# A change to a kernel

A Trainium2 kernel in raw Bass. Each change is traced through the code before it is run; then its result is given, and at the end why.

## The inputs

From the reference program:

~~~python
D_MODEL = 1024
BATCH = 1
SEQ = 2048
DEPTH = 1
MIX_WIDTH = D_MODEL
CONV_WIDTH = MIX_WIDTH // 2
CONV_GROUPS = 8
CONV_K = 3
GMLP_WIDTH = MIX_WIDTH - CONV_WIDTH
GMLP_HEADS = 8
GMLP_HEAD_DIM = GMLP_WIDTH // GMLP_HEADS
CHUNK = 128
IN_COLS = 3 * CONV_WIDTH + 2 * GMLP_WIDTH
MEM_LEN = 256
XA_HEADS = 4
XA_HEAD_DIM = D_MODEL // XA_HEADS
N_GROUPS = 4
EXPERTS_PER_GROUP = 8
N_EXPERTS = N_GROUPS * EXPERTS_PER_GROUP
TOP_K = 2
D_EXPERT = D_MODEL // 2
MOE_BLOCK = 128
EPS = 1e-6
kernel_name = "hymba_conv_gmlp_hmoe_layer"
_drawn_inputs = setup_inputs
def setup_inputs(seed: int = 0) -> dict:
    key = jax.random.key(seed)
    ks = jax.random.split(key, 32)
    f32 = jnp.float32
    def nrm(k, shape, fan_in):
        return jax.random.normal(k, shape, f32) * (fan_in ** -0.5)
    def gain(k, shape):
        return 1.0 + 0.01 * jax.random.normal(k, shape, f32)
    L = DEPTH
    return {
        "x": jax.random.normal(ks[0], (BATCH, SEQ, D_MODEL), f32),
        "mem": jax.random.normal(ks[1], (BATCH, MEM_LEN, D_MODEL), f32),
        "g_mix": gain(ks[2], (L, D_MODEL)),
        "w_in": nrm(ks[3], (L, D_MODEL, IN_COLS), D_MODEL),
        "conv_w": nrm(ks[4], (L, CONV_K, CONV_WIDTH), CONV_K),
        "g_v": gain(ks[5], (L, GMLP_WIDTH)),
        "w_s": nrm(ks[6], (L, GMLP_HEADS, CHUNK, CHUNK), CHUNK),
        "b_s": gain(ks[7], (L, GMLP_HEADS, CHUNK)),
        "g_out_conv": gain(ks[8], (L, CONV_WIDTH)),
        "g_out_gmlp": gain(ks[9], (L, GMLP_WIDTH)),
        "w_out": nrm(ks[10], (L, MIX_WIDTH, D_MODEL), MIX_WIDTH),
        "g_xattn": gain(ks[11], (L, D_MODEL)),
        "g_mem": gain(ks[12], (L, D_MODEL)),
        "w_q": nrm(ks[13], (L, D_MODEL, D_MODEL), D_MODEL),
        "w_k": nrm(ks[14], (L, D_MODEL, D_MODEL), D_MODEL),
        "w_v": nrm(ks[15], (L, D_MODEL, D_MODEL), D_MODEL),
        "w_o": nrm(ks[16], (L, D_MODEL, D_MODEL), D_MODEL),
        "g_ffn": gain(ks[17], (L, D_MODEL)),
        "w_grp": nrm(ks[18], (L, D_MODEL, N_GROUPS), D_MODEL),
        "b_grp": 0.01 * jax.random.normal(ks[19], (L, N_GROUPS), f32),
        "w_rt": nrm(ks[20], (L, D_MODEL, N_EXPERTS), D_MODEL),
        "b_rt": 0.01 * jax.random.normal(ks[21], (L, N_EXPERTS), f32),
        "w_gate": nrm(ks[22], (L, N_EXPERTS, D_MODEL, D_EXPERT), D_MODEL),
        "w_up": nrm(ks[23], (L, N_EXPERTS, D_MODEL, D_EXPERT), D_MODEL),
        "w_down": nrm(ks[24], (L, N_EXPERTS, D_EXPERT, D_MODEL), D_EXPERT),
        "g_final": gain(ks[25], (D_MODEL,)),
    }
def setup_inputs(seed=0):
    import zlib
    import numpy as np
    out = dict(_drawn_inputs(seed))
    spreads = {}
    factors = {'g_mix': 3.029,
     'g_v': 8.0,
     'b_s': 5.682,
     'g_out_conv': 5.056,
     'g_out_gmlp': 4.956,
     'g_xattn': 8.0,
     'g_mem': 8.0,
     'g_ffn': 3.985,
     'b_grp': 5.406,
     'b_rt': 7.5,
     'g_final': 5.612}
    for name, (base, spread) in spreads.items():
        noise = np.random.default_rng([zlib.crc32(name.encode()), seed]).standard_normal(out[name].shape)
        drawn = base * np.exp(spread * noise) if base else spread * noise
        out[name] = __import__('jax').numpy.asarray(drawn.astype(out[name].dtype))
    for name, factor in factors.items():
        out[name] = (out[name] * factor).astype(out[name].dtype)
    return out
~~~

## The kernel

This version passes the check below. Parts that the changes do not touch are left out, as marked.

~~~python
from contextlib import ExitStack
import concourse.bass as bass
import concourse.mybir as mybir
import numpy as np
F32 = mybir.dt.float32
F32R = mybir.dt.float32r
BF16 = mybir.dt.bfloat16
I32 = mybir.dt.int32
U32 = mybir.dt.uint32
ALU = mybir.AluOpType
ACT = mybir.ActivationFunctionType
AX = mybir.AxisListType
P = 128
D = 1024
KD = D // P
SEQ = 2048
# ... lines 17 to 19 left out
HEADS = 8
# ... lines 21 to 23 left out
MEM = 256
XHEADS = 4
XDIM = D // XHEADS
GROUPS = 4
PER_GROUP = 8
EXPERTS = GROUPS * PER_GROUP
DE = 512
# ... lines 31 to 35 left out
SLOTS = SEQ * 2 // SLOT + EXPERTS - 1
# ... lines 37 to 43 left out
GAIN_ROWS = at
# ... lines 45 to 57 left out
    waits = [(semaphore, snap(engine, value)) for semaphore, value in waits]
    for semaphore, value in waits:
# ... lines 60 to 65 left out
class Kept:
    def __init__(self, nc, ctx):
# ... lines 68 to 70 left out
        self.cols = sb("gain_cols", [P, GAIN_ROWS])
        self.logits = sb("logits", [P, TILES, GROUPS + EXPERTS])
        self.bias = sb("router_bias", [P, GROUPS + EXPERTS])
# ... lines 74 to 82 left out
def setup(nc, keep, ins):
    with ExitStack() as ctx:
        rows = ctx.enter_context(nc.sbuf_tensor("gain_rows", [GAIN_ROWS, P], F32))
# ... lines 86 to 94 left out
        def _(sp):
            for name in COLS:
# ... lines 97 to 99 left out
                sp.dma_start(rows[COLS[name]:COLS[name] + n, :], src).then_inc(loaded, 16)
            sp.dma_start(keep.bias[:, 0:GROUPS], ins["b_grp"].broadcast_to((P, GROUPS))).then_inc(bias_in, 16)
            sp.dma_start(keep.bias[:, GROUPS:], ins["b_rt"].broadcast_to((P, EXPERTS))).then_inc(bias_in, 16)
# ... lines 103 to 111 left out
        def _(pe):
            pe.wait_ge(loaded, 16 * len(COLS))
            pe.wait_ge(ident_ready, 1)
            pe.transpose(ps[:, 0:GAIN_ROWS], rows[:], keep.ident[0:GAIN_ROWS, 0:GAIN_ROWS]).then_inc(turned, 1)
        @block.vector
        def _(dve):
            dve.wait_ge(turned, 1)
            dve.tensor_copy(keep.cols[:], ps[:, 0:GAIN_ROWS]).then_inc(kept, 1)
def mixer(nc, keep, ins, x1):
    UNITS = 4 + 4 * 4
# ... lines 122 to 124 left out
    col = lambda name, k: keep.cols[:, COLS[name] + k:COLS[name] + k + 1]
    with ExitStack() as ctx:
# ... lines 127 to 160 left out
        half = sb("neg_half", [P, HEADS])
        wo_in, wo_hi_done, wo_lo_done = sem("wo_in"), sem("wo_hi_done"), sem("wo_lo_done")
        raw_in = [sem(f"w_raw_in{b}") for b in range(2)]
# ... lines 164 to 196 left out
        def _(sp):
            def load_x(tiles, t):
                row = snap(sp, (tiles + t) * P)
                sp.wait_ge(xT_ps, tiles + t + 1)
                sp.dma_start(xin[:, t % 2], x[0, bass.ds(row, P), :]).then_inc(x_in[t % 2], 16)
            def load_unit(units, u):
                sp.wait_ge(hi_done, units + (u + 1))
                sp.wait_ge(lo_done, units + (u + 1))
                sp.dma_start(as_unit(w_raw, u), unit_source(u)).then_inc(raw_in[u % 2], 16)
            def step(i, last):
                units = snap(sp, i * UNITS)
                units_next = snap(sp, i * UNITS + UNITS)
                tiles = snap(sp, i * ST)
                tiles_next = snap(sp, i * ST + ST)
                for u in range(2, UNITS):
# ... lines 212 to 222 left out
                for t in range(ST):
                    row = snap(sp, (tiles + t) * P)
                    sp.dma_start(xres[:], x[0, bass.ds(row, P), :]).then_inc(res_in, 16)
# ... lines 226 to 233 left out
                    sp.dma_start(x1[bass.ds(row, P), :], xres[:]).then_inc(x1_out, 16)
# ... lines 235 to 249 left out
        def _(pool):
            def inverse_root(ss, out, n, ready, ms, done, k, ahead=0):
# ... lines 252 to 254 left out
                pool.tensor_tensor(out, out, half[:, 0:out.shape[-1]], ALU.pow).then_inc(done, 1)
# ... lines 256 to 286 left out
            pool.memset(half[:], -0.5).then_inc(pool_const, 1)
# ... lines 288 to 298 left out
        def _(act):
            def split_raw(out, uses16, u, k):
                act.wait_ge(raw_in[u % 2], uses16)
# ... lines 302 to 320 left out
            def step(i, last):
                units = snap(act, i * UNITS)
                units_next = snap(act, i * UNITS + UNITS)
                uses = snap(act, i * (UNITS * 8))
                uses_next = snap(act, i * (UNITS * 8) + UNITS * 8)
# ... lines 326 to 330 left out
                used = snap(act, i * UNITS + 2)
                for u in range(UNITS):
                    g, which = divmod(u - 4, 4)
                    if u + 2 < UNITS:
# ... lines 335 to 385 left out
        def _(dve):
# ... lines 387 to 396 left out
            def turn_x(tiles, t):
                dve.wait_ge(hT_hi_done, tiles + (t + 2))
                cols = slice(t * P, (t + 1) * P)
                dve.tensor_tensor(hT_lo[:, :, cols], bank[:, 2:4, :].rearrange("p b (k n) -> p (b k) n", n=P),
                                  f32(hT_hi[:, :, cols]), ALU.subtract).then_inc(hT_lo_done, 1)
# ... lines 402 to 404 left out
            def step(i, last):
                units = snap(dve, i * UNITS)
                units_next = snap(dve, i * UNITS + UNITS)
                used = snap(dve, i * UNITS + 2)
# ... lines 409 to 412 left out
                for u in range(UNITS):
                    g, which = divmod(u - 4, 4)
                    if u + 2 < UNITS:
# ... lines 416 to 521 left out
        def _(pe):
# ... lines 523 to 530 left out
            def step(i, last):
                units = snap(pe, i * UNITS)
# ... lines 533 to 539 left out
                for u in range(UNITS):
# ... lines 541 to 544 left out
                    if u < 4:
                        for kk in range(2):
                            for t in range(ST):
                                k, cols = 2 * u + kk, slice(t * P, (t + 1) * P)
                                mm = product(pe, bank[:, t], hT_hi[:, k, cols], hT_lo[:, k, cols],
# ... lines 550 to 570 left out
                def out_part(t, part):
                    cols = slice(t * P, (t + 1) * P)
# ... lines 573 to 575 left out
                    for c in range(4 * part, 4 * part + 4):
                        for n_half in range(2):
                            w = slice(n_half * 512, (n_half + 1) * 512)
                            mm = product(pe, bank[:, pair + n_half], yT_hi[:, c, cols], yT_lo[:, c, cols],
# ... lines 580 to 618 left out
def folding(nc, keep, ins, fold):
    MT = MEM // P
    DC = XDIM // P
    with ExitStack() as ctx:
# ... lines 623 to 625 left out
        raw = sb("fold_raw", [P, 2, 2048])
# ... lines 627 to 633 left out
        ssm, rm, half = sb("ssm", [P, MT]), sb("rm", [P, MT]), sb("fold_half", [P, MT])
# ... lines 635 to 643 left out
        col = lambda i: keep.cols[:, COLS["g_xattn"] + i:COLS["g_xattn"] + i + 1]
        mem_raw = raw[:, 1].rearrange("p (t n) -> p t n", t=MT)
# ... lines 646 to 651 left out
        def _(sp):
            sp.dma_start(mem_raw, ins["mem"][0].rearrange("(t p) n -> p t n", p=P)).then_inc(mem_in, 16)
            sp.dma_start(gain[:], ins["g_mem"].broadcast_to((P, D))).then_inc(mem_in, 16)
            by_k = lambda w, h: ins[w][0, :, bass.ds(h * XDIM, XDIM)].rearrange("(k p) n -> p k n", p=P)
            def load_k(h):
                sp.dma_start(raw[:, 0].rearrange("p (k n) -> p k n", k=KD), by_k("w_k", h)).then_inc(k_in, 16)
            def load_v(h):
                sp.dma_start(raw[:, 1].rearrange("p (k n) -> p k n", k=KD), by_k("w_v", h)).then_inc(v_in, 16)
# ... lines 660 to 662 left out
            def step(h, last):
                n = snap(sp, h + 1)
                sp.wait_ge(k_lo, n)
                sp.dma_start(raw[:, 0].rearrange("p (k n) -> p k n", k=KD), by_k("w_q", h)).then_inc(q_in, 16)
                sp.wait_ge(v_lo, n)
                sp.dma_start(raw[:, 1].rearrange("p (c n) -> p c n", c=DC),
                             ins["w_o"][0, bass.ds(h * XDIM, XDIM), :].rearrange("(c p) n -> p c n", p=P)).then_inc(o_in, 16)
# ... lines 670 to 676 left out
        def _(pool):
            pool.memset(half[:], -0.5).then_inc(half_set, 1)
# ... lines 679 to 682 left out
            pool.tensor_tensor(rm[:], rm[:], half[:], ALU.pow).then_inc(mem_r, 1)
        @block.scalar
        def _(act):
# ... lines 686 to 690 left out
            act.activation(w_hi[:, 0], raw[:, 0], ACT.Copy).then_inc(k_hi, 1)
            act.wait_ge(mem_ps, 1)
            act.activation(memT_hi[:], bank[:, 0:4].rearrange("p b (k n) -> p (b k) n", n=MEM), ACT.Copy).then_inc(mem_hi, 1)
            def split_k(h):
                act.wait_ge(k_in, snap(act, h * 16 + 16))
                act.wait_ge(a_ps, snap(act, h + 1))
                act.activation(w_hi[:, 0], raw[:, 0], ACT.Copy).then_inc(k_hi, 1)
            def split_v(h):
                act.wait_ge(v_in, snap(act, h * 16 + 16))
                act.wait_ge(b_ps, snap(act, h + 1))
                act.activation(w_hi[:, 1], raw[:, 1], ACT.Copy).then_inc(v_hi, 1)
            def step(h, last):
# ... lines 703 to 712 left out
                act.activation(w_hi[:, 1], raw[:, 1], ACT.Copy).then_inc(o_hi, 1)
# ... lines 714 to 716 left out
                for i in CHUNKS:
                    mm = act.activation(fold.a_hi[:, i, bass.ds(h * MEM, MEM)], bank[:, 4 + i // 2, (i % 2) * MEM:(i % 2 + 1) * MEM],
# ... lines 719 to 722 left out
                act.activation(fold.b_hi[:, bass.ds(h * MT, MT), :].rearrange("p m n -> p (m n)"),
# ... lines 724 to 729 left out
        def _(dve):
# ... lines 731 to 738 left out
            dve.tensor_tensor(w_lo[:, 0], raw[:, 0], f32(w_hi[:, 0]), ALU.subtract).then_inc(k_lo, 1)
# ... lines 740 to 745 left out
            def step(h, last):
# ... lines 747 to 750 left out
                low(w_lo[:, 1], raw[:, 1], w_hi[:, 1], o_hi, n, o_lo)
                if not last:
                    low(w_lo[:, 0], raw[:, 0], w_hi[:, 0], k_hi, snap(dve, h + 2), k_lo)
                for at, i in enumerate(CHUNKS):
                    here = bass.ds(h * MEM, MEM)
# ... lines 756 to 761 left out
                here = bass.ds(h * MT, MT)
                low(fold.b_lo[:, here, :].rearrange("p m n -> p (m n)"), bank[:, 0:4].rearrange("p b n -> p (b n)"),
                    fold.b_hi[:, here, :].rearrange("p m n -> p (m n)"), b_hi, n, b_lo)
                if not last:
                    low(w_lo[:, 1], raw[:, 1], w_hi[:, 1], v_hi, snap(dve, h + 2), v_lo)
            low(w_lo[:, 1], raw[:, 1], w_hi[:, 1], v_hi, 1, v_lo)
            heads(dve, step)
        @block.tensor
        def _(pe):
# ... lines 771 to 780 left out
            def step(h, last):
                n = snap(pe, h + 1)
                n16 = snap(pe, h * 16 + 16)
                def project(b, out, ready, done):
                    pe.wait_ge(ready, n)
                    for c in range(DC):
                        for k in range(KD):
                            cols = slice(c * P, (c + 1) * P)
                            mm = product(pe, bank[:, out, c * MEM:(c + 1) * MEM], wide(w_hi, b)[:, k, cols],
                                         wide(w_lo, b)[:, k, cols], memT_hi[:, k], memT_lo[:, k], k == 0, k == KD - 1)
# ... lines 791 to 795 left out
                for c in range(DC):
                    for k in range(KD):
                        mm = pe.transpose(bank[:, 2 * c + k // 4, (k % 4) * P:(k % 4 + 1) * P],
                                          wide(raw, 0)[:, k, c * P:(c + 1) * P], keep.ident[:])
# ... lines 800 to 804 left out
                for k in CHUNKS:
                    if k == 2:
                        pe.wait_ge(vT_l, n)
                    for c in range(DC):
                        cols = slice(c * D + k * P, c * D + (k + 1) * P)
                        mm = product(pe, bank[:, 4 + k // 2, (k % 2) * MEM:(k % 2 + 1) * MEM], w_hi[:, 0, cols], w_lo[:, 0, cols],
# ... lines 811 to 813 left out
                for t in range(MT):
                    for nh in range(2):
                        for c in range(DC):
                            cols = slice(c * D + nh * 512, c * D + (nh + 1) * 512)
                            mm = product(pe, bank[:, 2 * t + nh], vT_hi[:, c, t * P:(t + 1) * P], vT_lo[:, c, t * P:(t + 1) * P],
                                         w_hi[:, 1, cols], w_lo[:, 1, cols], c == 0, c == DC - 1)
                mm.then_inc(b_ps, 1)
            heads(pe, step)
def xattn(nc, keep, ins, fold, x1, x2, h3):
    with ExitStack() as ctx:
# ... lines 824 to 835 left out
        wr = sb("w_router", [P, KD, GROUPS + EXPERTS])
        ss1, rs1, ss3, r3, half = [sb(n, [P, 1]) for n in ("ss1", "rs1", "ss3", "r3", "att_half")]
# ... lines 838 to 848 left out
        W = GROUPS + EXPERTS
# ... lines 850 to 859 left out
        def _(sp):
# ... lines 861 to 863 left out
            def step(i):
                if has(i, 1):
                    row, n1, n2 = snap(sp, (i + 1) * P), snap(sp, i + 1), snap(sp, i + 2)
                    wait_apart(sp, sp_passed, (t1_ps, n1))
                    wait_apart(sp, sp_passed, (sq1, n2))
                    sp.dma_start(xa[:], x1[bass.ds(row, P), :]).then_inc(xa_in, 16)
                if has(i, -1):
                    row = snap(sp, (i - 1) * P)
                    stored = snap(sp, i * 16)
                    sp.dma_start(xb[:], x1[bass.ds(row, P), :]).then_inc(xb_in, 16)
                    sp.wait_ge(x2_done, snap(sp, i * 1))
                    sp.dma_start(x2[bass.ds(row, P), :], xb[:]).then_inc(x2_out, 16)
                    sp.wait_ge(h3_done, snap(sp, i + 1))
                    sp.dma_start(h3[bass.ds(row, P), :], h3_sb[:]).then_inc(h3_out, 16)
# ... lines 878 to 881 left out
        def _(pool):
            pool.memset(half[:], -0.5).then_inc(half_set, 1)
            pool.wait_ge(half_set, 1)
            def root1(j):
# ... lines 886 to 889 left out
                pool.tensor_tensor(rs1[:], rs1[:], half[:], ALU.pow).then_inc(ms1b, 1)
                wait_apart(pool, passed, (ms1b, n1))
                pool.tensor_scalar(rs1[:], rs1[:], float(XDIM) ** -0.5, None, ALU.mult).then_inc(r1_done, 1)
            def root3(j):
# ... lines 894 to 897 left out
                pool.tensor_tensor(r3[:], r3[:], half[:], ALU.pow).then_inc(r3_done, 1)
# ... lines 899 to 908 left out
        def _(act):
# ... lines 910 to 914 left out
            def exps(j):
# ... lines 916 to 919 left out
                for h in range(XHEADS):
                    cols = slice(h * MEM, (h + 1) * MEM)
                    e = act.activation(prob[:, cols], scored[:, cols], ACT.Exp, bias=shift[:, h:h + 1], scale=rs1[:],
# ... lines 923 to 955 left out
        def _(dve):
# ... lines 957 to 959 left out
            def keep_logits(j):
                dve.wait_ge(l_ps, snap(dve, j + 1))
                dve.tensor_copy(keep.logits[:, bass.ds(j, 1), :], scored[:, 0:W].unsqueeze(1)).then_inc(logit_done, 1)
# ... lines 963 to 1001 left out
            gain = keep.cols[:, COLS["g_ffn"]:COLS["g_ffn"] + KD]
# ... lines 1003 to 1007 left out
        def _(pe):
# ... lines 1009 to 1016 left out
            def times(out, a_hi, a_lo, b_hi, b_lo, done):
                for k in range(KD):
                    for nh in range(2):
                        cols = slice(nh * 512, (nh + 1) * 512)
                        mm = product(pe, out[:, cols], a_hi[:, k], a_lo[:, k], b_hi[:, k, cols], b_lo[:, k, cols],
                                     k == 0, k == KD - 1)
                mm.then_inc(done, 1)
            def turn3(j):
                pe.wait_ge(h3_done, snap(pe, j + 2))
                pe.wait_ge(pT_l, snap(pe, j + 3) if has(j, 1) else TILES + 1)
                turn(prob_ps, h3_sb, t3_ps)
            def route(j):
                pe.wait_ge(h3T_done, snap(pe, j + 3))
                pe.wait_ge(exp_done, snap(pe, j + 4) if has(j, 2) else TILES + 1)
                for k in range(KD):
                    mm = pe.matmul(scored[:, 0:W], h3T[:, k], wr[:, k], start=(k == 0), stop=(k == KD - 1))
                mm.then_inc(l_ps, 1)
            def step(i):
                if has(i, 0):
                    pe.wait_ge(xT_l, snap(pe, i + 2))
                    pe.wait_ge(exp_done, snap(pe, i + 1))
                    pe.wait_ge(logit_done, snap(pe, i + 1))
                    times(scored, xT_hi, xT_lo, fold.a_hi, fold.a_lo, s_ps)
                if has(i, 1):
                    turn1(i + 1)
                if has(i, -2):
                    turn3(i - 2)
                if has(i, -1):
                    pe.wait_ge(pT_l, snap(pe, i + 1))
                    if has(i, -2):
                        pe.wait_ge(x2_done, snap(pe, i - 1))
                    times(mixed, pT_hi, pT_lo, fold.b_hi, fold.b_lo, o_ps)
                if has(i, -2):
                    route(i - 2)
                if has(i, 0):
                    pe.wait_ge(prob_done, snap(pe, i + 1))
                    pe.wait_ge(pT_l, snap(pe, i + 1))
                    pe.wait_ge(h3T_done, snap(pe, i + 1))
                    turn(prob_ps, prob, p_ps)
            pe.sem_inc(p_ps, 1)
            pe.wait_ge(wr_ready, 1)
            turn1(0)
            steps(pe, step)
            pe.wait_ge(logit_done, TILES + 2)
            turn3(TILES - 1)
# ... lines 1062 to 1068 stand in the diff
        self.rows = sb("token_rows", [P, 2, TILES], U32)
        self.gates = sb("gates", [P, 2, TILES])
        self.plan = sb("plan", [1, 2, SLOTS + 1], I32)
        self.slots = sb("active_slots", [1, 1], I32)
GU, DN = KD, DE // P
UNITS = GU + DN
class Staged:
    def __init__(self, nc, ctx):
        sb = lambda n, d=F32: ctx.enter_context(nc.sbuf_tensor(n, [P, UNITS, 1024], d))
        self.raw, self.hi, self.lo = sb("moe_raw"), sb("moe_w_hi", F32R), sb("moe_w_lo", F32R)
def gate_up_source(ins, expert, k):
    return [ins[w][0, bass.ds(expert, 1), k * P:(k + 1) * P, :].rearrange("e p n -> (e p) n") for w in ("w_gate", "w_up")]
def routing(nc, keep, ins, routed, staged):
    W = GROUPS + EXPERTS
    S1 = SLOTS + 1
    PAIRS = 2 * TILES
    FAR = 3.0e38
    with ExitStack() as ctx:
        sb = lambda n, s, d=F32: ctx.enter_context(nc.sbuf_tensor(n, s, d))
        sem = semaphores(nc, ctx)
        bank = ctx.enter_context(nc.psum_tensor("route_ps", [P, 8, 512], F32))
        bias = keep.bias
        logits = keep.logits
        grp = sb("grp", [P, TILES, 8])
        grp_top, grp_at = sb("grp_top", [P, TILES, 8]), sb("grp_at", [P, TILES, 8], U32)
        grp_exp, grp_sum = sb("grp_exp", [P, TILES, GROUPS]), sb("grp_sum", [P, TILES])
        grp_id = sb("grp_id", [P, TILES])
        mask, far = sb("mask", [P, TILES, GROUPS]), sb("far", [P, TILES, GROUPS])
        inside = sb("inside", [P, TILES, EXPERTS])
        exp_top, exp_at = sb("exp_top", [P, TILES, 8]), sb("exp_at", [P, TILES, 8], U32)
        ids = sb("ids", [P, 2, TILES])
        gap, ratio, den = sb("gap", [P, TILES]), sb("ratio", [P, TILES]), sb("den", [P, TILES])
        chosen = sb("chosen", [P, 2, TILES, EXPERTS])
        both = sb("both", [P, TILES, EXPERTS], BF16)
        PAD_T = TILES // 2
        so_far = sb("so_far", [P, 2, PAD_T + TILES + 1, EXPERTS], BF16)
        last = (TILES - 1).bit_length() % 2
        picked = sb("picked", [P, 2, TILES, EXPERTS])
        before = sb("before", [P, TILES, EXPERTS])
        count_i, slots_i = sb("count_i", [P, EXPERTS], I32), sb("slots_i", [P, EXPERTS], I32)
        PAD_E = EXPERTS // 2
        held = sb("held", [P, 2, EXPERTS])
        sums = sb("held_sums", [P, 2, 2, PAD_E + EXPERTS])
        starts = sb("starts", [P, 2, EXPERTS])
# ... lines 1113 to 1117 left out
        iota_e = sb("iota_e", [P, EXPERTS])
# ... lines 1119 to 1122 left out
        slot = sb("slot", [S1, 3])
        ended, expert = sb("ended", [S1, 3, EXPERTS]), sb("slot_expert", [S1, 3])
        spans = sb("spans", [P, 2, EXPERTS])
        at_slot, at_sum = sb("at_slot", [S1, 2, 3, EXPERTS]), sb("at_sum", [S1, 2, 3])
        second, second_b = sb("second", [S1, 3]), sb("second_b", [S1, 3], BF16)
        row, words = sb("row_before", [S1, 1]), sb("words", [S1, 2])
        made, chain = sem("pool_made"), sem("route_chain")
        staged_in = [sem(f"staged_in{k}") for k in range(GU)]
# ... lines 1131 to 1137 left out
        def _(sp):
            for k in range(GU):
                for half, source in enumerate(gate_up_source(ins, 0, k)):
                    sp.dma_start(staged.raw[:, k, half * DE:(half + 1) * DE], source).then_inc(staged_in[k], 16)
        @block.gpsimd
        def _(pool):
            pool.iota(iota_e[:], pattern=[[1, EXPERTS]], base=0, channel_multiplier=0,
# ... lines 1145 to 1151 left out
            pool.iota(slot[:], pattern=[[1, 3]], base=-1, channel_multiplier=1,
# ... lines 1153 to 1157 left out
            pool.affine_select(out=earlier[:], in_=ones_b[:], compare_op=ALU.is_gt, fill=0.0, base=0,
                               pattern=[[1, P]], channel_multiplier=-1).then_inc(made, 1)
            for k in range(GU):
                pool.wait_ge(staged_hi, k + 1)
                pool.tensor_tensor(staged.lo[:, k], staged.raw[:, k], f32(staged.hi[:, k]), ALU.subtract).then_inc(staged_lo, 1)
        @block.scalar
        def _(act):
            for k in range(GU):
                if k == GU // 2:
                    act.wait_ge(grp_ready, 1)
                    act.activation(grp_exp[:], grp_exp[:], ACT.Exp).then_inc(grp_exped, 1)
                gain = keep.cols[:, COLS["g_ffn"] + k:COLS["g_ffn"] + k + 1]
                act.wait_ge(staged_in[k], 32)
                act.activation(staged.raw[:, k], staged.raw[:, k], ACT.Copy, scale=gain).then_inc(scaled, 1)
                act.wait_ge(scaled, k + 1)
                act.activation(staged.hi[:, k], staged.raw[:, k], ACT.Copy).then_inc(staged_hi, 1)
# ... lines 1174 to 1176 left out
        def _(pe):
# ... lines 1178 to 1180 left out
            pe.matmul(bank[:, 1, 0:EXPERTS], ones_b[:], so_far[:, last, PAD_T + TILES], start=True, stop=True)
# ... lines 1182 to 1189 left out
            pe.matmul(bank[0:S1, 3, 0:1], earlier[0:S1, 0:S1], second_b[:, 0:1], start=True, stop=True).then_inc(ordered, 1)
            pe.wait_ge(words_ready, 1)
            for k in range(2):
                mm = pe.transpose(bank[0:1, 4, k * S1:(k + 1) * S1], words[:, k:k + 1], keep.ident[0:S1, 0:S1])
            mm.then_inc(words_turned, 1)
        @block.vector
        def _(dve):
            steps = [0]
            def link(instruction):
                steps[0] += 1
                instruction.then_inc(chain, 1)
                dve.wait_ge(chain, steps[0])
# ... lines 1202 to 1235 left out
            for c in range(2):
                link(dve.tensor_tensor(chosen[:, c], bcast(iota_e[:], 1, (P, TILES, EXPERTS)),
                                       bcast(ids[:, c], 2, (P, TILES, EXPERTS)), ALU.is_equal))
# ... lines 1239 to 1256 left out
            copy(held[:, 1], bank[:, 1, 0:EXPERTS])
# ... lines 1258 to 1262 left out
            while step < EXPERTS:
                link(dve.tensor_tensor(sums[:, 1 - at, :, PAD_E:], sums[:, at, :, PAD_E:],
                                       sums[:, at, :, PAD_E - step:PAD_E + EXPERTS - step], ALU.add))
                at, step = 1 - at, 2 * step
            end = sums[:, at, 0, PAD_E:]
            link(dve.tensor_tensor(starts[:], sums[:, at, :, PAD_E:], held[:], ALU.subtract))
            link(dve.scalar_tensor_tensor(before[:], bcast(starts[:, 0], 1, (P, TILES, EXPERTS)), float(SLOT),
                                          bank[:, 0].rearrange("p (t e) -> p t e", e=EXPERTS), ALU.mult, ALU.add))
            flat2 = lambda tile: tile[:].rearrange("p c t e -> p (c t) e")
            flat_s = lambda tile: tile[:].rearrange("p c t -> p (c t)")
            for c in range(2):
                link(dve.tensor_tensor(picked[:, c], chosen[:, c], before[:], ALU.mult))
            link(dve.tensor_reduce(flat_s(dest), flat2(picked), AX.X, ALU.add))
            copy(dest_i[:], dest[:])
            link(dve.tensor_scalar(part_i[:, 0], dest_i[:], P - 1, None, ALU.bitwise_and))
            link(dve.tensor_scalar(part_i[:, 1], dest_i[:], 7, None, ALU.arith_shift_right))
            copy(part[:], part_i[:])
            col = lambda k: part[:, k].rearrange("p c t -> p (c t)")
            link(dve.tensor_tensor(place[:], bcast(iota_r[:], 1, (P, PAIRS, P)), bcast(col(0), 2, (P, PAIRS, P)), ALU.is_equal))
            link(dve.tensor_tensor(blocks[:, 0], bcast(iota_r[:, 0:LISTED], 1, (P, PAIRS, LISTED)),
                                   bcast(col(1), 2, (P, PAIRS, LISTED)), ALU.is_equal))
            link(dve.tensor_scalar(blocks[:, 1], blocks[:, 0], iota_p[:], None, ALU.mult))
            dve.tensor_tensor(blocks[:, 2], blocks[:, 0], bcast(iota_t[:], 2, (P, PAIRS, LISTED)), ALU.mult).then_inc(blocks_ready, 1)
            three = (S1, 3, EXPERTS)
            link(dve.tensor_tensor(ended[:], bcast(end[0:S1], 1, three), bcast(slot[:], 2, three), ALU.is_le))
            link(dve.tensor_reduce(expert[:], ended[:], AX.X, ALU.add))
            link(dve.tensor_scalar(expert[:], expert[:], float(EXPERTS - 1), None, ALU.min))
            link(dve.tensor_tensor(ended[:], bcast(iota_e[0:S1], 1, three), bcast(expert[:], 2, three), ALU.is_equal))
            link(dve.scalar_tensor_tensor(spans[:, 0], starts[:, 0], float(SLOT), held[:, 1], ALU.mult, ALU.add))
            link(dve.scalar_tensor_tensor(spans[:, 1], starts[:, 0], -float(SLOT), starts[:, 1], ALU.mult, ALU.add))
            for k in range(2):
                link(dve.tensor_tensor(at_slot[:, k], ended[:], bcast(spans[0:S1, k], 1, three), ALU.mult))
            link(dve.tensor_reduce(at_sum[:].rearrange("p k j -> p (k j)"), at_slot[:].rearrange("p k j e -> p (k j) e"), AX.X, ALU.add))
            link(dve.scalar_tensor_tensor(second[:], slot[:], -float(SLOT), at_sum[:, 0], ALU.mult, ALU.add))
            link(dve.tensor_scalar(second[:], second[:], float(P), None, ALU.is_gt))
            link(dve.scalar_tensor_tensor(second[:], slot[:], 0.0, second[:], ALU.is_ge, ALU.mult))
            dve.tensor_copy(second_b[:], second[:]).then_inc(second_ready, 1)
            link(dve.scalar_tensor_tensor(row[:], slot[:, 0:1], float(SLOT), at_sum[:, 1, 0:1], ALU.mult, ALU.add))
            link(dve.tensor_scalar(row[:], row[:], 0.0, float(2 * SEQ), ALU.max, ALU.min))
            link(dve.tensor_tensor(words[:, 0:1], end[0:S1, EXPERTS - 1:EXPERTS], slot[:, 1:2], ALU.is_gt))
            def field(k, bit, of):
                link(dve.scalar_tensor_tensor(words[:, k:k + 1], of, float(1 << bit), words[:, k:k + 1], ALU.mult, ALU.add))
            field(0, Routed.SECOND, second[:, 1:2])
            field(0, Routed.NEXT, second[:, 2:3])
            field(0, Routed.PREVIOUS, second[:, 0:1])
# ... lines 1308 to 1313 stand in the diff
                                     ALU.mult, ALU.add).then_inc(words_ready, 1)
            copy(routed.slots[:], end[0:1, EXPERTS - 1:EXPERTS])
            dve.wait_ge(listed, 1)
            copy(list_f[:], bank[:, 2, LISTED:2 * LISTED])
            link(dve.scalar_tensor_tensor(list_f[:], list_f[:], float(P), bank[:, 2, 0:LISTED], ALU.mult, ALU.add))
            copy(routed.tokens[:], list_f[:])
            link(dve.tensor_tensor(flat2(picked), flat2(chosen), bcast(spans[:, 1], 1, (P, PAIRS, EXPERTS)), ALU.mult))
            link(dve.tensor_reduce(flat_s(part_f), flat2(picked), AX.X, ALU.add))
            link(dve.tensor_tensor(dest[:], dest[:], part_f[:], ALU.add))
            copy(routed.rows[:], dest[:])
            dve.wait_ge(words_turned, 1)
            copy(routed.plan[:], bank[0:1, 4, 0:2 * S1].rearrange("p (k s) -> p k s", k=2))
def moe(nc, keep, ins, routed, staged, h3, y):
    EARLY = GU - 1
    ON_POOL = (GU + 1, GU + 3)
    w_down = ins["w_down"]
    raw, w_hi, w_lo = staged.raw, staged.hi, staged.lo
    with ExitStack() as ctx:
        sb = lambda n, s, d=F32: ctx.enter_context(nc.sbuf_tensor(n, s, d))
        sem = semaphores(nc, ctx)
        bank = ctx.enter_context(nc.psum_tensor("moe_ps", [P, 8, 512], F32))
        pair = lambda b: bank[:, b:b + 2].rearrange("p b n -> p (b n)")
        by_chunk = lambda ap: ap.rearrange("p (k n) -> p k n", n=P)
        index = [sb(f"token_index_{b}", [P, 1], U32) for b in "AB"]
        tokens = [sb(f"moe_x_{b}", [P, D]) for b in "AB"]
        xT_hi = [sb(f"moe_xT_hi_{b}", [P, KD, P], F32R) for b in "AB"]
        xT_lo = [sb(f"moe_xT_lo_{b}", [P, KD, P], F32R) for b in "AB"]
        silu = [sb(f"silu_{b}", [P, DE]) for b in "AB"]
        hid = [sb(f"hidden_{b}", [P, DE]) for b in "AB"]
        hT_hi = [sb(f"hidT_hi_{b}", [P, DN, P], F32R) for b in "AB"]
        hT_lo = [sb(f"hidT_lo_{b}", [P, DN, P], F32R) for b in "AB"]
        y_sb = [sb(f"y_sb_{b}", [P, D]) for b in "AB"]
        raw_in = [sem(f"moe_raw_in{b}") for b in range(UNITS)]
        hi_done, lo_dve, lo_pool = sem("moe_hi_done"), sem("moe_lo_dve"), sem("moe_lo_pool")
        gu_used, down_used = sem("gu_used"), sem("down_used")
        y_set, index_ready, pool_passed = sem("y_set"), [sem(f"index_ready_{b}") for b in "AB"], sem("moe_pool_passed")
        sp_passed = sem("moe_sp_passed")
        gathered = [sem(f"gathered_{b}") for b in "AB"]
        x_ps = [sem(f"x_ps_{b}") for b in "AB"]
        xT_h = [sem(f"moe_xT_h_{b}") for b in "AB"]
        xT_l = [sem(f"moe_xT_l_{b}") for b in "AB"]
        gu_ps, down_ps = sem("gu_ps"), sem("down_ps")
# ... lines 1356 to 1358 left out
        hT_h = [sem(f"hidT_h_{b}") for b in "AB"]
        hT_l = [sem(f"hidT_l_{b}") for b in "AB"]
        y_kept = [sem(f"y_kept_{b}") for b in "AB"]
        y_out = [sem(f"y_out_{b}") for b in "AB"]
        block = ctx.enter_context(nc.Block())
        gain = lambda k: keep.cols[:, COLS["g_ffn"] + k:COLS["g_ffn"] + k + 1]
        halves = lambda ap: ap.rearrange("p (h n) -> p h n", h=2)
        def word(engine, slot, k=0):
            return engine.value_load(routed.plan[0:1, k, bass.ds(slot, 1)], min_val=0, max_val=(1 << 24) - 1)
        def field(engine, of, first, width=1):
            return snap(engine, (of >> first) & ((1 << width) - 1))
        class Blocks:
            def __init__(self, engine, plan):
                self.has_b, self.next_b, self.had_b = (
                    field(engine, plan, f) for f in (Routed.SECOND, Routed.NEXT, Routed.PREVIOUS))
                self.before = field(engine, plan, Routed.ORDER, 6)
                self.here = snap(engine, self.before + self.had_b)
                self.next = snap(engine, self.here + self.has_b)
        def steps(engine, step):
            step(0, word(engine, 0))
            with engine.Fori(1, SLOTS) as i:
                plan = word(engine, i)
                with engine.If(field(engine, plan, Routed.ACTIVE) == 1):
                    step(i, plan)
        def behind(engine):
            slots = engine.value_load(routed.slots[0:1, 0:1], min_val=EXPERTS, max_val=SLOTS)
            return slots, word(engine, slots)
        def staging(u):
            return (GU + u) % UNITS
        def arrived(i, u):
            return i * 32 + 32
        def lows_of_dve(u):
            return sum(1 for v in range(u + 1) if v not in ON_POOL)
        def split(i, u):
            if u in ON_POOL:
                return lo_pool, i * len(ON_POOL) + (ON_POOL.index(u) + 1)
            return lo_dve, i * (UNITS - len(ON_POOL)) + (GU + lows_of_dve(u))
        @block.sync
        def _(sp):
            def load_gu(expert, k, b):
                for half, source in enumerate(gate_up_source(ins, expert, k)):
                    sp.dma_start(raw[:, b, half * DE:(half + 1) * DE], source).then_inc(raw_in[b], 16)
# ... lines 1401 to 1417 stand in the diff
            def gather(slot, b, count):
                pool.tensor_copy(index[b][:], routed.tokens[:, bass.ds(slot * 2 + b, 1)]).then_inc(index_ready[b], 1)
                wait_apart(pool, pool_passed, (index_ready[b], count))
                pool.indirect_dma_start(out=tokens[b][:], out_offset=None, in_=h3[:, :],
                                        in_offset=bass.IndirectOffsetOnAxis(ap=index[b][:, :1], axis=0)).then_inc(gathered[b], 16)
            def step(i, plan):
                blocks = Blocks(pool, plan)
                next_b, b_next = blocks.next_b, blocks.next
                wait_apart(pool, pool_passed, (x_ps[0], i + 1))
                gather(i + 1, 0, i + 2)
                with pool.If(next_b == 1):
                    wait_apart(pool, pool_passed, (x_ps[1], b_next))
                    gather(i + 1, 1, b_next)
                for u in ON_POOL:
                    pool.wait_ge(hi_done, snap(pool, i * UNITS + (GU + u + 1)))
                    pool.tensor_tensor(w_lo[:, u], raw[:, staging(u)], f32(w_hi[:, u]), ALU.subtract).then_inc(lo_pool, 1)
                if not isinstance(i, int):
                    store(i, blocks, plan)
            def store(i, blocks, plan):
                row = field(pool, plan, Routed.ROW, 13).with_bounds(min_val=0, max_val=2 * SEQ)
                wait_apart(pool, pool_passed, (y_out[0], i * 16))
                wait_apart(pool, pool_passed, (y_out[1], blocks.before * 16))
                wait_apart(pool, pool_passed, (y_kept[0], i + 1))
                pool.dma_start(y[bass.ds(row, P), :], y_sb[0][:]).then_inc(y_out[0], 16)
                with pool.If(blocks.had_b == 1):
                    wait_apart(pool, pool_passed, (y_kept[1], blocks.before + 1))
                    pool.dma_start(y[bass.ds(row + P, P), :], y_sb[1][:]).then_inc(y_out[1], 16)
            gather(0, 0, 1)
            with pool.If(field(pool, word(pool, 0), Routed.SECOND) == 1):
                gather(0, 1, 1)
            for b in range(2):
                pool.memset(y_sb[b][:], 0.0).then_inc(y_set, 1)
            pool.wait_ge(y_set, 2)
            for b in range(2):
                pool.dma_start(y[2 * SEQ + b * P:2 * SEQ + (b + 1) * P, :], y_sb[b][:]).then_inc(y_out[b], 16)
            steps(pool, step)
            slots, plan = behind(pool)
            blocks = Blocks(pool, plan)
            store(slots, blocks, plan)
            wait_apart(pool, pool_passed, (y_out[0], slots * 16 + 16))
            wait_apart(pool, pool_passed, (y_out[1], blocks.here * 16))
        @block.tensor
        def _(pe):
# ... lines 1461 to 1464 left out
            def gate_up(i, b, last):
                for k in range(GU):
# ... lines 1467 to 1470 left out
                    for half in range(2):
                        cols = slice(half * DE, (half + 1) * DE)
                        mm = product(pe, bank[:, 2 + 2 * b + half], xT_hi[b][:, k], xT_lo[b][:, k],
                                     w_hi[:, k, cols], w_lo[:, k, cols], k == 0, k == GU - 1)
# ... lines 1475 to 1478 left out
            def down(i, b, last, final):
                for k in range(DN):
                    if b == 0:
                        semaphore, count = split(i - 1, GU + k) if not final else (
                            (lo_dve, i * (UNITS - len(ON_POOL)) + GU) if k % 2 == 0 else (lo_pool, i * len(ON_POOL)))
                        pe.wait_ge(semaphore, snap(pe, count))
                    for half in range(2):
                        cols = slice(half * 512, (half + 1) * 512)
                        mm = product(pe, bank[:, (0, 6)[b] + half], hT_hi[b][:, k], hT_lo[b][:, k],
                                     w_hi[:, GU + k, cols], w_lo[:, GU + k, cols], k == 0, k == DN - 1)
# ... lines 1489 to 1492 left out
            def turn_hidden(i, had_b, b_here):
# ... lines 1494 to 1496 left out
                with pe.If(had_b == 1):
                    turn(hid[1], bank[:, 5], hid_ps[1])
            def turn_tokens(slot, b_before, has_b, b_until):
                pe.wait_ge(gathered[0], snap(pe, slot * 16 + 16))
                pe.wait_ge(y_kept[1], snap(pe, b_before))
                turn(tokens[0], pair(6), x_ps[0])
                with pe.If(has_b == 1):
# ... lines 1504 to 1506 left out
            def finish(i, had_b, b_done, final=False):
# ... lines 1508 to 1510 left out
                with pe.If(had_b == 1):
# ... lines 1512 to 1515 left out
                with pe.Else():
                    down(i, 0, True, final)
            def step(i, plan):
# ... lines 1519 to 1526 left out
                with pe.If(has_b == 1):
# ... lines 1528 to 1532 left out
                with pe.Else():
# ... lines 1534 to 1541 left out
            turn_tokens(0, 1, field(pe, word(pe, 0), Routed.SECOND), 1)
# ... lines 1543 to 1548 left out
        def _(act):
            def high(i, u):
                b = staging(u)
                act.wait_ge(raw_in[b], snap(act, arrived(i, u)))
                if u < GU:
                    act.wait_ge(gu_used, snap(act, i * GU + (u + 1)))
                elif not isinstance(i, int):
                    act.wait_ge(down_used, snap(act, i * DN - (DN - 1 - (u - GU))))
                act.activation(w_hi[:, u], raw[:, b], ACT.Copy, scale=gain(u) if u < GU else 1.0).then_inc(hi_done, 1)
# ... lines 1558 to 1560 left out
            def turned_hidden(i, had_b, b_before):
                act.wait_ge(hid_ps[0], snap(act, i * 1))
                act.activation(hT_hi[0][:], by_chunk(bank[:, 4]), ACT.Copy).then_inc(hT_h[0], 1)
                with act.If(had_b == 1):
                    act.wait_ge(hid_ps[1], snap(act, b_before))
                    act.activation(hT_hi[1][:], by_chunk(bank[:, 5]), ACT.Copy).then_inc(hT_h[1], 1)
            def turned_tokens(slot, b, count):
                act.wait_ge(x_ps[b], snap(act, count))
                act.activation(xT_hi[b][:], by_chunk(pair((6, 4)[b])), ACT.Copy).then_inc(xT_h[b], 1)
            def turn_next(slot, next_b, b_next):
                turned_tokens(slot, 0, slot + 1)
                with act.If(next_b == 1):
                    turned_tokens(slot, 1, b_next + 1)
# ... lines 1574 to 1577 left out
            def results(i, blocks):
                with act.If(blocks.had_b == 1):
                    result(0, down_ps, blocks.before, i * 1)
                    result(1, down_used, i * DN, blocks.before)
                with act.Else():
                    result(0, down_used, i * DN, i * 1)
            def step(i, plan):
# ... lines 1585 to 1589 left out
                with act.If(has_b == 1):
# ... lines 1591 to 1593 left out
                    gate(i, 1, gu_used, i * GU + GU)
                with act.Else():
                    for u in range(EARLY):
                        high(i, u)
                    gate(i, 0, gu_used, i * GU + GU)
                turn_next(i + 1, blocks.next_b, blocks.next)
                for u in range(EARLY, UNITS):
# ... lines 1601 to 1603 left out
            act.sem_inc(hi_done, GU)
            act.sem_inc(y_kept[0], 1)
            act.sem_inc(y_kept[1], 1)
            turn_next(0, field(act, word(act, 0), Routed.SECOND), 1)
# ... lines 1608 to 1613 left out
        def _(dve):
            def low(i, u):
                b = staging(u)
                if u not in ON_POOL:
                    dve.wait_ge(hi_done, snap(dve, i * UNITS + (GU + u + 1)))
                    if u < GU:
                        dve.scalar_tensor_tensor(w_lo[:, u], raw[:, b], gain(u), f32(w_hi[:, u]),
                                                 ALU.mult, ALU.subtract).then_inc(lo_dve, 1)
                    else:
                        dve.tensor_tensor(w_lo[:, u], raw[:, b], f32(w_hi[:, u]), ALU.subtract).then_inc(lo_dve, 1)
# ... lines 1624 to 1629 left out
            def turned_hidden(i, had_b, b_before):
                dve.wait_ge(hT_h[0], snap(dve, i * 1))
                dve.tensor_tensor(hT_lo[0][:], by_chunk(bank[:, 4]), f32(hT_hi[0][:]), ALU.subtract).then_inc(hT_l[0], 1)
                with dve.If(had_b == 1):
                    dve.wait_ge(hT_h[1], snap(dve, b_before))
                    dve.tensor_tensor(hT_lo[1][:], by_chunk(bank[:, 5]), f32(hT_hi[1][:]), ALU.subtract).then_inc(hT_l[1], 1)
            def turned_tokens(slot, b, count):
                dve.wait_ge(xT_h[b], snap(dve, count))
                dve.tensor_tensor(xT_lo[b][:], by_chunk(pair((6, 4)[b])), f32(xT_hi[b][:]), ALU.subtract).then_inc(xT_l[b], 1)
            def turn_next(slot, next_b, b_next):
                turned_tokens(slot, 0, slot + 1)
                with dve.If(next_b == 1):
                    turned_tokens(slot, 1, b_next)
            def step(i, plan):
# ... lines 1644 to 1648 left out
                with dve.If(has_b == 1):
# ... lines 1650 to 1653 left out
                with dve.Else():
# ... lines 1655 to 1658 left out
                for u in range(EARLY, UNITS):
                    low(i, u)
            dve.sem_inc(lo_dve, GU)
# ... lines 1662 to 1664 left out
            turn_next(0, field(dve, word(dve, 0), Routed.SECOND), 1)
# ... lines 1666 to 1669 left out
def combine(nc, keep, ins, routed, x2, y, out):
    BUFS = 4
    STEPS = TILES // BUFS
    with ExitStack() as ctx:
# ... lines 1674 to 1681 left out
        ss, r, half = sb("final_ss", [P, BUFS]), sb("final_r", [P, BUFS]), sb("final_half", [P, 1])
# ... lines 1683 to 1699 left out
        def _(sp):
            def load(j, b):
                row = snap(sp, j * (BUFS * P) + b * P)
                sp.dma_start(xs[b][:], x2[bass.ds(row, P), :]).then_inc(x_in[b], 16)
            def step(j):
                for b in range(BUFS):
                    row = snap(sp, j * (BUFS * P) + b * P)
                    sp.wait_ge(scaled, snap(sp, j * BUFS + (b + 1)))
                    sp.dma_start(out[0, bass.ds(row, P), :], outs[b][:]).then_inc(stored[b], 16)
# ... lines 1709 to 1717 left out
        def _(pool):
            def gather(j, b):
                for c in range(2):
                    pool.tensor_copy(index[b][c][:], routed.rows[:, c, bass.ds(j * BUFS + b, 1)]).then_inc(index_ready, 1)
                wait_apart(pool, passed, (index_ready, j * (2 * BUFS) + (2 * b + 2)))
                for c in range(2):
                    pool.indirect_dma_start(out=ys[b][c][:], out_offset=None, in_=y[:, :],
                                            in_offset=bass.IndirectOffsetOnAxis(ap=index[b][c][:, :1], axis=0)).then_inc(y_in[b], 16)
            def step(j):
                for b in range(BUFS):
# ... lines 1728 to 1736 left out
                    pool.tensor_tensor(r[:, b:b + 1], r[:, b:b + 1], half[:], ALU.pow).then_inc(root_ready, 1)
            pool.memset(half[:], -0.5).then_inc(half_set, 1)
# ... lines 1739 to 1755 left out
        def _(dve):
            def step(j):
                for b in range(BUFS):
                    n = j * BUFS + (b + 1)
                    gate = lambda c: routed.gates[:, c, bass.ds(j * BUFS + b, 1)]
# ... lines 1761 to 1774 left out
def hybrid_layer_kernel(nc, out, **ins):
    dram = lambda name, rows: nc.dram_tensor(name, (rows, D), F32, kind="Internal").ap()
    x1, x2, h3 = dram("x1", SEQ), dram("x2", SEQ), dram("h3", SEQ)
    y = dram("y_rows", 2 * SEQ + SLOT)
    with ExitStack() as ctx:
# ... lines 1780 to 1785 left out
        routed = Routed(nc, ctx)
# ... lines 1787 to 1791 left out
_INS = ["x", "mem", "g_mix", "w_in", "conv_w", "g_v", "w_s", "b_s", "g_out_conv", "g_out_gmlp", "w_out",
        "g_xattn", "g_mem", "w_q", "w_k", "w_v", "w_o", "g_ffn", "w_grp", "b_grp", "w_rt", "b_rt",
        "w_gate", "w_up", "w_down", "g_final"]
# ... lines 1795 to 1809 left out
~~~

## The check

Each version is built for the chip and then run in the instruction-level simulator with its race detector on. The run must end, and the outputs must be finite and agree with the reference within bounds. A version can fail by a data race, a semaphore race, a deadlock, NaN or inf, wrong values, a read of memory that it has not written, or a refusal by the build. The simulator fills memory that was never written with NaN and refuses most reads of bytes that still belong to an earlier tile.

## Change 1, to the kernel above

~~~diff
--- before.py
+++ after.py
@@ -1062,7 +1062,7 @@
             route(TILES - 1)
 class Routed:
     ACTIVE, SECOND, NEXT, PREVIOUS, ORDER, ROW = 0, 1, 2, 3, 4, 10
-    EXPERT, FOLLOWING = 0, 5
+    EXPERT, FOLLOWING, GOES_ON = 0, 5, 10
     def __init__(self, nc, ctx):
         sb = lambda n, s, d=F32: ctx.enter_context(nc.sbuf_tensor(n, s, d))
         self.tokens = sb("block_tokens", [P, LISTED], U32)
@@ -1308,6 +1308,8 @@
             field(0, Routed.ROW, row[:])
             copy(words[:, 1:2], expert[:, 1:2])
             field(1, Routed.FOLLOWING, expert[:, 2:3])
+            link(dve.tensor_tensor(row[:], end[0:S1, EXPERTS - 1:EXPERTS], slot[:, 2:3], ALU.is_gt))
+            field(1, Routed.GOES_ON, row[:])
             link(dve.tensor_scalar(words[:, 0:1], words[:, 0:1], float(1 << Routed.ORDER), None, ALU.add))
             dve.wait_ge(ordered, 1)
             dve.scalar_tensor_tensor(words[:, 0:1], bank[0:S1, 3, 0:1], float(1 << Routed.ORDER), words[:, 0:1],
@@ -1401,17 +1403,24 @@
             def step(i, plan):
                 experts = word(sp, i, 1)
                 own, following = (field(sp, experts, f, 5) for f in (Routed.EXPERT, Routed.FOLLOWING))
-                for u in range(UNITS):
+                goes_on = field(sp, experts, Routed.GOES_ON)
+                def wait_free(u):
                     if not isinstance(i, int):
                         wait_apart(sp, sp_passed, split(i - 1, u))
-                    if u < GU:
-                        load_gu(following, u, staging(u))
-                    else:
-                        rows = slice((u - GU) * P, (u - GU + 1) * P)
-                        for half in range(2):
-                            cols = slice(half * 512, (half + 1) * 512)
-                            sp.dma_start(raw[:, staging(u), cols],
-                                         w_down[0, bass.ds(own, 1), rows, cols].rearrange("e p n -> (e p) n")).then_inc(raw_in[staging(u)], 16)
+                with sp.If(goes_on == 1):
+                    for k in range(GU):
+                        wait_free(k)
+                        load_gu(following, k, staging(k))
+                with sp.Else():
+                    for k in range(GU):
+                        sp.sem_inc(raw_in[staging(k)], 32)
+                for k in range(DN):
+                    wait_free(GU + k)
+                    for half in range(2):
+                        cols = slice(half * 512, (half + 1) * 512)
+                        sp.dma_start(raw[:, staging(GU + k), cols],
+                                     w_down[0, bass.ds(own, 1), k * P:(k + 1) * P, cols].rearrange("e p n -> (e p) n")
+                                     ).then_inc(raw_in[staging(GU + k)], 16)
             steps(sp, step)
         @block.gpsimd
         def _(pool):
~~~

### Trace

1. The hunks in order.
- Hunk 1 adds the bit position `GOES_ON = 10` for plan word 1.
- Hunk 2 (routing, Vector): rewrites `row` with `end[31] > slot[:, 2]` and folds it into `words[:, 1]` as bit 10.
- Hunk 3 (moe, sync engine): reads `goes_on`. With 1, the eight gate/up loads of the following expert run as before. With 0, they become `sp.sem_inc(raw_in[staging(k)], 32)`. The down loads are kept with `wait_free(GU + k)`. It touches `raw`, `raw_in[0..11]`, `sp_passed`, `lo_dve` and `lo_pool`.

2. Word 1 arithmetic. `expert` is clamped to 31, so bits 0..4 hold expert, bits 5..9 following, and bit 10 adds 1024. The maximum is 31 + 992 + 1024 = 2047, exact in fp32 and under `max_val=(1 << 24) - 1`. `field(sp, experts, Routed.FOLLOWING, 5)` masks 5 bits, so the new bit does not leak into it. Closed.

3. Is `row` still needed when it is overwritten? Its last reader is `field(0, Routed.ROW, row[:])`, wrapped in `link`, which increments `chain` and waits. The overwrite comes later on the same engine, after that wait. The new `tensor_tensor` is linked too, and `field(1, Routed.GOES_ON, row[:])` reads it after the wait. Its operands are `[S1, 1]` in SBUF, the same shape as the `words[:, 0:1]` ACTIVE line. The linked chain orders the new writes before `words_ready`. Closed.

4. Value of the flag. `slot` is iota with base -1, step 1 and channel multiplier 1, so `slot[p, j] = p + j - 1`, and `slot[p, 2] = p + 1`. With N active slots, `goes_on` is 1 for i + 1 < N and 0 for i = N - 1. `behind` states N is at least 32 (`min_val=EXPERTS`). So step 0 always takes the If branch, and exactly one executed step, i = N - 1, takes Else, since steps from N on are skipped by ACTIVE. The Else branch really runs.

5. Staging map. With GU = 8, DN = 4 and UNITS = 12, `staging(u) = (8 + u) % 12`. Gate/up u = 0..3 use buffers 8..11, u = 4..7 use 0..3, and down u = 8..11 use 4..7. Each buffer is used once per step, with two DMAs of 16. Hence `arrived(i, u) = i * 32 + 32`.

6. Do the counts in the last step balance? For i = N - 1 the Scalar engine waits `raw_in[8] >= N * 32` in `high(N-1, 0)`. Earlier steps supply (N - 1) * 32 and the `sem_inc` adds 32. The total matches, so the missing loads cause no hang. The split there reads the old contents of buffer 8, which step N - 2 loaded, so nothing unwritten is read. The weights made from it belong to a slot that does not exist, since `finish` of the last real slot needs only its down units. Closed for values and for the end count.

7. Is the `sem_inc` ordered after the previous step's wait on the same semaphore? Previously, each gate/up load at step i came after `wait_apart(sp, sp_passed, split(i - 1, u))`. That split's low half waits `hi_done`, and the matching high waits `raw_in[b]` at `arrived(i - 1, u)`. So the old increments of step i could start only after the wait of step i - 1 had passed. The Else branch has no `wait_free(k)` before its `sem_inc`.

8. Take N = 40, u = 0, b = 8. The dynamic trips 38 and 39 are the last two active ones.
- Sync engine, step 38 (`goes_on` 1): it waits split(37, 0), then issues two DMAs into `raw[:, 8]`, which are to bring `raw_in[8]` from 38*32 = 1216 to 1248.
- It goes on with units 1..7 and then the down loads after split(37, 8..11).
- Step 39 (`goes_on` 0): it loads the plan word, enters Else and does `sem_inc(raw_in[8], 32)`.
- Scalar engine, step 38: `high(38, 0)` waits `raw_in[8] >= 38*32 + 32 = 1248`.

If the `sem_inc` comes before the two DMAs have landed, 1216 + 32 = 1248 meets that wait with none of the new data present.

9. Could something else on the sync engine order it? The waits between the step 38 issue and the step 39 `sem_inc` are split(37, 1..7) and split(37, 8..11). All of them concern step 37's splits, and none implies that step 38's gate/up loads have landed or that `high(38, 0)` has passed. The value load of the plan word reads only `routed.plan`. The `wait_free(GU + k)` of step 39, which waits for split(38, 8..11), stands after the Else block, too late. Issuing order gives no help: the Trainium skill's page "DMA: Bandwidth & Descriptors" says only the full completion count tells that the data has landed, and that increments of different sources sharing a semaphore can fill each other's count.

10. Do the other units share this? Unit 7 (buffer 3) is the most exposed: `load_gu(following, 7, 3)` at step 38 is the last gate/up load before four pairs of down loads, and `high(38, 7)` is a late split (EARLY = 7). All eight semaphores 8..11 and 0..3 have the same missing order. The consequence would be a Scalar read of `raw[:, b]` while the DMA writes it, a data race that follows from the semaphore wait passing too soon.

11. The If branch and the down loads. `wait_free(k)` stands before each load as before, with the same expressions and the same destination and source slices. `wait_free` skips the wait for the static step 0 through `isinstance(i, int)`. `wait_apart` inside an If is also used by the gpsimd stream; its body is left out. Nothing is found there.

12. Weighing. The routing hunks and the final counts hold. The certain defect is the unordered `sp.sem_inc(raw_in[staging(k)], 32)` at the last active slot: the wait for `arrived(N-2, k)` can be met by DMA completions or by this increment. It is present whatever the timing. The memory race and wrong weights are possible only as its results. The forecast is a semaphore race reported on `raw_in`, with a data race on `raw` as the second candidate.

Verdict before the run: it fails with a semaphore race (chance of passing: 6 in 100).

### Result

The version failed with a semaphore race.

~~~text
SemaphoreRace: Activation (I-10225) waits for semaphore $108 moe_raw_in8 >= 1024, which can be met by SP (I-7360) (incremented it to 1008), SP (I-7361) (incremented it to 1024) and also by SP (I-7433) (incremented it to 1056): on hardware the wait may pass after either.
~~~

## Trying a fix

Steps 7 to 9 found this fault. Here 1024 is `arrived(31, 0)`; the DMAs of step 31 supply 1008 and 1024, and the `sem_inc` of step 32 supplies 1056, so N is 33. The `Else` increment must follow step 31's wait, which `wait_free(k)` supplies.

~~~diff
--- before.py
+++ after.py
@@ -1414,4 +1414,5 @@
                 with sp.Else():
                     for k in range(GU):
+                        wait_free(k)
                         sp.sem_inc(raw_in[staging(k)], 32)
                 for k in range(DN):
~~~

The wait for `split(i - 1, k)` puts each increment after the low half, hence after `hi_done` and the raced wait, for all eight semaphores. Step i - 1 always produces that count, and the earlier kernel waited on it in the same order, so a deadlock is unlikely. The totals stay the same. The left-out body of `wait_apart` inside a branch is a small risk, as is the final split of old weights, which no printed line uses. Chance of passing: 90 in 100.

The patched version passed the check.

The run confirms that `wait_free(k)` before each `Else` increment cures the race; the patched version was not run on a chip. The gate/up loads of the last active step are still skipped. It orders slightly more than needed, since the increment also waits for the low half. The increment also need not follow step 31's wait, as was said before the run: it may instead follow the DMA increments that this wait counts. So a wait for `raw_in[staging(k)]` at `i * 32` would be another cure (not run). That "no printed line uses" the final split rests on left-out lines of `step` and `finish`; the pass supports it, but no run tested it alone.

## Why change 1 failed

The rule behind the message: an increment that a wait does not count, but that could help meet the wait in place of one it counts, must be ordered after that wait, or after the increments that the wait counts. Ordered after neither, such an increment races. The passing kernel kept this with `wait_apart(sp, sp_passed, split(i - 1, u))` before every dynamic load. The Trainium skill's DMA page adds that data has landed only at the DMAs' full increment. A chip can be harmed: the printed waits let Activation read `raw[:, 8]` before the loads land (not run).

The trace in hindsight. The forecast was right, and by the real cause. Steps 7, 8 and 9 decided it, and they hold; the N = 40 of step 8 was only an example. Step 9 leans on a skill passage about two DMAs sharing a semaphore, which is a neighbouring case to a `sem_inc`. Step 10 is right that all eight semaphores lack the order, but its ranking of unit 7 as the most exposed is not shown: its loads are issued last, yet its split is also late, and the message names only `moe_raw_in8`. Step 6's claim about `finish` and step 11's view of `wait_apart` rest on left-out lines. The pass of the patched version agrees with both, and with the flag and the final counts, though no run tested them alone. The race on `raw` named in step 12 follows from the same missing wait, and no race was reported once `wait_free(k)` was there.

To carry over. When a skipped DMA is replaced by a bare semaphore increment to keep counts equal, check that the increment is ordered after the consumer's previous wait, or after the increments which that wait counts. Keeping the wait that stood before the DMA is one way.
